# A change to a kernel

A Trainium2 kernel in raw Bass. Each change is traced through the code before it is run; then its result is given, and at the end why.

## The inputs

From the reference program:

~~~python
D_MODEL = 1024
BATCH = 1
SEQ = 128
DEPTH = 1
DEC_BATCH = 1
DEC_SEQ = 256
PAST_LEN = 128
GRID_W = 64
H_A = 8
DH_A = 64
D_A = H_A * DH_A
WIN_H_MAX = 8
WIN_W = 16
KEY_BLOCK_W = 2 * WIN_W
D_CONV = 512
CONV_W = 3
H_C = 4
DK_C = 128
DV_C = 128
D_CK = H_C * DK_C
D_CV = H_C * DV_C
CHUNK = 16
N_EXPERTS = 64
N_GROUPS = 8
EXPERTS_PER_GROUP = N_EXPERTS // N_GROUPS
TOPK_GROUPS = 4
TOP_K = 8
D_EXPERT = 256
D_SHARED = 256
ROUTED_SCALE = 2.5
N_MOD = 6
EPS = 1e-6
NEG_BIG = -1e30
LOG_FLOOR = 1e-30
SPLIT_SIZES = (D_A, D_A, D_A, D_CONV, D_CONV, D_CONV, D_CK, D_CK, D_CK, D_CV, D_CV, D_MODEL, D_MODEL, D_MODEL)
D_IN = 3 * D_A + 3 * D_CONV + 3 * D_CK + 2 * D_CV + 3 * D_MODEL
kernel_name = 'hybrid_diffusion_na_conv_hgrn2_moe_step'
~~~

The reference program's inputs, by name, type and shape:

~~~text
x_prompt: float32 [1, 128, 1024]
x_sample: float32 [1, 256, 1024]
cache_k: float32 [1, 1, 128, 8, 64]
cache_v: float32 [1, 1, 128, 8, 64]
state_hgrn: float32 [1, 1, 2, 4, 128, 128]
c: float32 [1, 1024]
c_ctx: float32 [1024]
norm1_g: float32 [1, 1024]
norm2_g: float32 [1, 1024]
w_ada: float32 [1, 1024, 6144]
b_ada: float32 [1, 6144]
w_in: float32 [1, 1024, 8704]
rpb: float32 [1, 8, 15, 31]
w_conv: float32 [1, 3, 512]
lb_fwd: float32 [1, 512]
lb_bwd: float32 [1, 512]
hgrn_norm_g: float32 [1, 512]
w_br_a: float32 [1, 512, 1024]
w_br_b: float32 [1, 512, 1024]
w_br_c: float32 [1, 512, 1024]
w_out: float32 [1, 1024, 1024]
w_router: float32 [1, 1024, 64]
b_router: float32 [1, 64]
w_gate: float32 [1, 64, 1024, 256]
w_up: float32 [1, 64, 1024, 256]
w_down: float32 [1, 64, 256, 1024]
w_sh_gate: float32 [1, 1024, 256]
w_sh_up: float32 [1, 1024, 256]
w_sh_down: float32 [1, 256, 1024]
final_norm_g: float32 [1024]
~~~

## The kernel

This version passes the check below. Parts that the changes do not touch are left out, as marked.

~~~python
from contextlib import ExitStack
import numpy as np
import concourse.bass as bass
from concourse import mybir
F32 = mybir.dt.float32
F32R = mybir.dt.float32r
I32 = mybir.dt.int32
U32 = mybir.dt.uint32
ALU = mybir.AluOpType
ACT = mybir.ActivationFunctionType
AX = mybir.AxisListType
P = 128
D = 1024
KD = D // P
NT = 3
T = NT * P
CTX = P
GRID_W = 64
NH, DH = 8, 64
HC = 4
WCH = 512
NE, TOPK, NG, TOPG = 64, 8, 8, 4
DE = 256
ROUTED_SCALE = 2.5
EPS = 1e-6
NEG_BIG = -1e30
LOG_FLOOR = 1e-30
LEVELS = (2, 4, 8, 16, 32, 64, 128)
LATE = ([("src", 1)] + [("br", i) for i in range(4)] + [("src", 2)] + [("br", i) for i in range(4, 8)])
LATE_LOW_AT = {4: [("src", 1), ("br", 0)], 5: [("br", 1)], 6: [("br", 2)], 7: [("br", 3)], 9: [("src", 2)],
               10: [("br", 4)], 12: [("br", 5)], 14: [("br", 6)], 16: [("br", 7)]}
CG = 32
HALF = P // 2
BIG0 = NE
RTAB = P
RPAD = RTAB + 8
UNITS_MAX = NE // 2 * 3
BODY = 12
PASSES = UNITS_MAX // BODY
BR_EARLY = 7
HO_BANK = (6, 4, 5)
SH_BANK = (4, 5, 0)
WS, XGS, AHEAD, GAHEAD = 4, 3, 4, 3
NOWHERE = 4096
TAIL_BANK = (0, 2, 6)
PT_BANK = (4, 6, 7)
K_ID, K_SEL, K_MASK, K_LEV, K_SCAN, K_TRI, K_ONE, K_R128, K_TOK, K_COL, K_T8, K_END, K_SUB = range(13)
K_W = [P, 2 * P, GRID_W, 7 * P, T, P, P, P, NT * 4, 2, NG * NG, 0, RTAB]
K_AT = [sum(K_W[:i]) for i in range(14)]
C_N1, C_N2, C_C, C_ADA, C_LB, C_CONV, C_HG = range(7)
C_W = [KD, KD, 2 * KD, 4 * KD, 2 * HC, 12, HC]
C_AT = [sum(C_W[:i]) for i in range(8)]
def shape_constants():
# ... lines 54 to 63 left out
    put(K_SCAN, np.tile((np.arange(T) % P != 0).astype(np.float32), (P, 1)))
# ... lines 65 to 68 left out
    put(K_R128, np.tile(p[None, :].astype(np.float32), (P, 1)))
# ... lines 70 to 74 left out
    put(K_SUB, np.tile(np.where(r < BIG0, r % 2 * HALF - 1, -1 - P * (r - BIG0))[None].astype(np.float32), (P, 1)))
    g = np.arange(NG)
    put(K_T8, np.tile((g[None, :] < g[:, None]).astype(np.float32).reshape(1, -1), (P, 1)))
    return k
IN_CHUNKS = ["v", "ic", "q", "k", "u", "gb", "gc", "qc", "zf", "zb", "oc"] + [f"g{n}" for n in range(6)]
TOK_CHUNKS = ("v", "ic")
ADA_IN = {name: 4 + n for n, name in enumerate(("qc", "zf", "zb", "oc", "g0", "g1", "g2", "g3"))}
ADA_PLACE = {c: n for n, c in enumerate((4, 5, 10, 11, 6, 7, 8, 9))}
EARLY = 4
STREAM = ([x for n, name in enumerate(IN_CHUNKS)
# ... lines 85 to 88 left out
SLOT_OF = {key: n for n, key in enumerate(STREAM)}
ISSUE = list(range(len(STREAM)))
# ... lines 91 to 93 left out
NSLOT = 3
SPLIT = ("q", "k", "u", "gb", "gc", "qc", "zf", "zb", "oc")
def projection_units():
    units = []
    for n in range(EARLY):
        units.append(("ada", n, 0))
    for c, name in enumerate(IN_CHUNKS):
        for j in range(NT if name in TOK_CHUNKS else 4):
            units.append((name, c, j))
            if j == 2 and name in ADA_IN:
                units.append(("ada", ADA_IN[name], 0))
    return units
UNITS = projection_units()
AFTER = {}
for _n, (_name, _c, _j) in enumerate(UNITS):
    AFTER[("ada", _c) if _name == "ada" else _name] = _n + 1
FOUR_BANKS = AFTER["zf"]
SPLIT_G = [n for n, (name, c, j) in enumerate(UNITS) if name[0] == "g" and name[1].isdigit()]
# ... lines 112 to 126 left out
        elif name not in TOK_CHUNKS and j % 2:
            s.append(("split", nxt, j // 2))
    return s
def schedule():
    s = [("csilu",), ("norm1",), ("unit", 0), ("xt", 0), ("modt", 0), ("unit", 1), ("xt", 1), ("modt", 1), ("mods", 0)]
    for k in range(KD):
        s.append(("vk", k))
        if k in (1, 2):
            s.append(("unit", k + 1))
        if k == 3:
            s += [("modt", 2), ("modt", 3), ("mods", 1), ("ic_split",), ("n_high",)]
    att = s_heads = 0
    fill = []
    for n, (name, c, j) in enumerate(UNITS):
        if n < EARLY:
            continue
        if n + 1 > AFTER["zb"]:
            if name == "ada":
                fill[-1] += unit_stages(n)
            else:
                fill.append(unit_stages(n))
            continue
        s += unit_stages(n)
        if n + 1 > AFTER["k"] and att <= NH and j % 2 == 0 and name != "ada":
            if att > 0:
                s.append(("probs_t", att - 1))
            if att < NH:
                s.append(("scores", att))
            att += 1
        elif att > 0 and j % 2 == 1 and name != "ada" and s_heads < att - 1:
            s.append(("values", s_heads))
            s_heads += 1
        if name == "zf":
            s.append(("conv", j))
        if n + 1 == AFTER["k"]:
            s.append(("cache",))
    stages = [(("gates",), 3), (("decays",), 1), (("sums",), 3), (("ops", 0), 1)]
    for i in range(16):
        stages += [(("level", i), 0 if i < 15 else 1), (("ops", i + 1) if i < 15 else ("carry",), 1 if i < 15 else 4)]
    for stage, n in stages:
        s += [stage] + sum(fill[:n], [])
        fill = fill[n:]
    assert not fill
    s += [("carry_t",), ("late_sig",), ("late_high", "src", 1), ("carry_products",), ("br", 0), ("br", 1), ("hout", 0), ("brm", 0), ("brm", 1),
          ("ho_sq", 0), ("ho_norm", 0), ("hout", 1), ("br", 2), ("ho_sq", 1), ("hout_t", 0), ("ho_norm", 1), ("hout", 2),
          ("br", 3), ("brm", 2), ("ho_sq", 2), ("ho_norm", 2), ("br", 4), ("brm", 3), ("hout_t", 1), ("br", 5), ("brm", 4),
          ("br", 6), ("brm", 5), ("hout_t", 2), ("brm", 6)]
    s += [("late_high", "br", 0), ("late_high", "br", 1), ("late_act", 0), ("late_act", 1), ("late_high", "br", 2),
          ("late_high", "br", 3), ("late_high", "src", 2)] + [("late_high", "br", i) for i in range(4, 7)]
    s += [("late_act", 2), ("gates_out",), ("late_high", "br", 7), ("branches",), ("mod2",), ("wout", 0, 0), ("wout", 0, 1), ("norm2", 0), ("wout", 1, 0),
          ("wout", 1, 1), ("norm2", 1), ("norm_t", 0), ("wout", 2, 0), ("norm_t", 1), ("wout", 2, 1),
          ("norm2", 2), ("route", 0), ("route", 1), ("sh_up", 0, 0, 1), ("norm_t", 2), ("route", 2), ("router",),
          ("rows", 0), ("sh_up", 0, 1, 4), ("rows", 1), ("sh_up", 0, 4, 7), ("counts",), ("rows", 2),
          ("sh_up", 0, 7, 8), ("sh_silu", 0), ("sh_up", 1, 0, 4), ("row",), ("table_t",), ("sh_up", 1, 4, 5), ("sh_hid", 0),
          ("table",), ("sh_up", 1, 5, 8), ("sh_silu", 1), ("index", 0), ("sh_hid", 1), ("index", 1), ("sh_up", 2, 0, 8),
          ("sh_silu", 2), ("sh_down", 0), ("index", 2), ("sh_down", 1), ("sh_hid", 2), ("sh_down", 2), ("index", 3)]
    return s
SCHEDULE = schedule()
assert SLOT_OF["sh", 0] % NSLOT == 0
assert [x for x in SCHEDULE if x[0] == "values"][-1][1] == NH - 1
def trunk(nc, x, consts, cols, b_gate, w_ada, w_in, w_br, w_out, rpb, cache_k, cache_v, state, w_router, b_router,
          w_sh_gate, w_sh_up, w_sh_down, w_gate, w_up, w_down, final_g, y, new_k, new_v, new_state):
    ada_rows = nc.dram_tensor("ada_rows", (P // CG, 2, 8 * WCH), F32, kind="Internal").ap()
    gate_rows = nc.dram_tensor("gate_rows", (4 * D,), F32, kind="Internal").ap()
    n2_rows = nc.dram_tensor("n2_rows", (T, D), F32, kind="Internal").ap()
    y_parts = nc.dram_tensor("y_parts", (T * TOPK, D), F32, kind="Internal").ap()
    with ExitStack() as ctx:
        def sb(name, shape, dt=F32):
            return ctx.enter_context(nc.sbuf_tensor(name, shape, dt))
        def sem(name):
            return ctx.enter_context(nc.semaphore(name))
        PS = ctx.enter_context(nc.psum_tensor("PS", [P, 8, 512], F32))
        K = sb("K", [P, K_AT[K_END]])
        C = sb("C", [P, C_AT[7]])
        kc = lambda i: K[:, K_AT[i]:K_AT[i] + K_W[i]]
        cc = lambda i: C[:, C_AT[i]:C_AT[i] + C_W[i]]
        ident = kc(K_ID)
# ... lines 204 to 206 left out
        def with_rounded(name, shape, n):
            with nc.sbuf_tensor(name + "_r", [P, n], F32R) as r:
                pass
            return sb(name, shape), r
# ... lines 211 to 219 left out
        def cut(t, at, shape, names="abcd"):
            n = int(np.prod(shape))
            v = t[:, at:at + n]
            if len(shape) == 1:
                return v
            ax = names[:len(shape)]
            return v.rearrange("p (" + " ".join(ax) + ") -> p " + " ".join(ax), **dict(zip(ax[:-1], shape[:-1])))
        G = cut(bigB, 0, (24, T))
        X = cut(bigB, 0, (NT, D))
        XN = cut(bigB, 3072, (NT, D))
        ADA = bigB[:, 6144:8192]
        EARLY_W = [bigB[:, 9216:13312], bigB[:, 13312:17408], bigB[:, 17408:21504], bigD[:, 0:4096]]
        pair = sel[:, :, 0]
        NHI = cut(bigB_r, 0, (KD, T))
        NLO = cut(nT_r, 0, (KD, T))
        WHI = cut(bigB_r, 3072, (2, KD, 256))
        WLO = cut(bigA_r, 0, (NSLOT, KD, 512))
        NHI2 = cut(bigC_r, 0, (KD, T))
        GHI = [cut(bigC_r, 3072, (KD, P)), cut(bigB_r, 12288, (KD, P))]
        ICH = cut(bigB_r, 13824, (KD, WCH))
        CK = bigB[:, 8192:8704]
        CKO = bigB[:, 8704:9216]
        ATT = 9216
        Q = cut(bigB, ATT, (4, T))
        KT = cut(bigB, ATT + 1536, (4, T))
        V = cut(bigB, ATT + 3072, (NT, 512))
        E = cut(bigB, ATT, (2, 768))
        QX = bigB[:, ATT + 1536:ATT + 2304]
        KX = bigB[:, ATT + 2304:ATT + 3072]
        KH = cut(bigB, ATT, (4, HC, P))
        KHT = cut(bigB, ATT + 2048, (4, HC, P))
        ST2 = cut(bigB, ATT, (2, HC, P))
        XH = cut(bigB, ATT, (NT, D))
        T1 = OQ = bigB[:, ATT + 3072:ATT + 3584]
        FG = bigB[:, ATT + 3584:ATT + 4608]
        UU = cut(bigB, 13824, (4, T))
        AT_ = cut(bigB, 13824, (HC, NT, P))
        OCT = UU
        GB = cut(bigB, 15360, (4, T))
        GC = cut(bigB, 16896, (4, 388))
        ZP = cut(bigB, 18448, (4, 388))
        KEY = cut(bigB, 16896, (2, HC, T))
        QC = cut(bigB, 20000, (HC, T))
        Z = cut(bigB, 21536, (2, HC, T))
        ADA_T = [bigB[:, 7168:7680], bigB[:, 7680:8192]]
        BIAS = cut(bigC, 0, (2, 2, T))
        CV = bigC[:, 1536:2048]
        CKT = cut(bigC, 2048, (4, P))
        SB = cut(bigC, 2560, (3, T))
        PR = cut(bigC, 3712, (3, T))
        PT = cut(bigC, 4864, (3, 2 * P))
        PTC = bigC[:, 5632:5760]
        EB = Z[:, :, :, CTX:T]
        STC = cut(bigC, 2048, (2, HC, P))
        OS = [bigC[:, 3072 + 512 * m:3584 + 512 * m] for m in range(NT)]
        MODP = cut(bigC, 5632, (2, 4, 2 * KD))
        ST = cut(bigC, 4608, (2, HC, P))
        GBC = cut(bigC, 0, (2, 2, D))
        csil_flat = csil[:, :, :].rearrange("p k c -> p (k c)")
        GRC = cut(csil_flat, 0, (8, 16))
        BGC = csil_flat[:, 128:144]
        SRC_H = [None, cut(nT_r, 0, (4, T)), cut(nT_r, 4 * T, (4, T))]
        SRC_L = [None, cut(bigB_r, 15360, (4, T)), cut(bigB_r, 13824, (4, T))]
        BRH = [cut(bigB_r, 16896 + 1024 * i, (4, 2 * P)) for i in range(7)] + [cut(bigB_r, 15360, (4, 2 * P))]
        IC = cut(bigD, 0, (NT, 512))
        OG = cut(bigD, 1536, (HC, T))
        OA = cut(bigD, 3072, (4, T))
        WSLOT = [bigB[:, 0:6144], bigA[:, 6144:12288], bigA[:, 0:6144], bigB[:, 13824:19968]]
        GU_W = [w[:, 0:4096].rearrange("p (g k n) -> p g k n", g=2, k=KD) for w in WSLOT]
        DN_W = [w[:, 4096:6144].rearrange("p (k n) -> p k n", k=2) for w in WSLOT]
# ... lines 290 to 292 left out
        XG = [bigB[:, 19968:20992], bigB[:, 20992:22016], nT_flat[:, 0:D]]
        HID = cut(bigB, 8192, (2, DE))
        HT = cut(bigB, 8704, (2, 2, P))
        HTH = cut(bigB_r, 8704, (2, 2, P))
        HTL = cut(bigB_r, 12288, (2, 2, P))
        DNH = [cut(bigC_r, 0, (2, D)), cut(bigD_r, 0, (2, D))]
        DNL = [cut(bigB_r, 4096, (2, D)), cut(bigA_r, 10240, (2, D))]
        SHO = [bigC[:, 0:D], bigC[:, D:2 * D], nT_flat[:, 2 * D:3 * D]]
        XT = cut(bigB, 6144, (2, KD, P))
        YS = cut(bigB, 22016, (2, D))
        HS = cut(bigB, 24064, (2, DE))
        WR = cut(bigD, 0, (KD, NE))
        BR = bigD[:, 512:576]
        SG = cut(bigD, 576, (NT, NE))
        SE = cut(bigD, 768, (NT, NE))
        SM = cut(bigD, 960, (NT, NE))
        MK = cut(bigD, 1152, (NT, NE))
        WW = cut(bigD, 1344, (NT, NE))
        M8 = cut(bigD, 1536, (NT, NG, 8))
        GB8 = cut(bigD, 1728, (NT, 8))
        CNT, BIG, END, STA, EON, TMP = (bigD[:, 2112 + 64 * i:2176 + 64 * i] for i in range(6))
        NSM, NBG, STS, STB, RC = (bigD[:, 1536 + 64 * i:1600 + 64 * i] for i in range(5))
        RK = cut(bigD, 1856, (NT, NE))
        TE = cut(bigC, 4864, (7, P))
        TER = cut(bigD, 3808, (NT, P))
        TAB = cut(bigD_r, 2496, (NT, RPAD, 3))
        POSR = cut(bigC, 4864, (NT, RPAD))
        GS = cut(bigD, 4160, (NT, NG))
        GK = cut(bigD, 4184, (NT, NG))
        T8 = cut(bigD, 4208, (NT, 8))
        WSUM = bigD[:, 4232:4235]
        SUBC = bigD[:, 4280:4280 + RTAB]
        RHS = cut(bigD_r, 4408, (2, 2, NT, 4))
        OH = cut(bigC_r, 4096, (2, NT, P))
        WC = bigD[:, 4260:4260 + BODY]
        NCNT = bigD[:, 4272:4273]
        IDX = sb("IDX", [P, BODY, 2], I32)
        ROW = sb("ROW", [1, RTAB + 4], I32)
        YG = ([cut(bigA, i, (2, D)) for i in (0, 2048, 6144, 8192)]
              + [cut(bigB, i, (2, D)) for i in (0, 2048, 6144, 13824, 15872, 19968)]
              + [cut(nT_flat, D, (2, D)), cut(bigD, 2048, (2, D))])
        OHT = cut(bigC, 4096, (2, NT, P))
        ACC = nT_flat[:, 0:D]
        TOKF = small[:, 92:94]
        SHG = cut(bigA, 0, (KD, 2 * DE))
        SHD = cut(bigA, 4096, (2, D))
        YN = XH
# ... lines 340 to 343 left out
        in_cache = sem("cache_then_shared_down_loaded")
# ... lines 345 to 443 left out
        sg_ready = sem("shared_gate_up")
        ss_done = sem("shared_silu")
        sh_hid = sem("shared_hidden")
        sht_ready = sem("shared_hidden_t")
        sht_taken = sem("shared_hidden_t_taken")
        shd_ready = sem("shared_down")
        sho_done = sem("shared_out")
        sh_added = sem("shared_added")
        gu_loaded = [sem(f"gate_up_loaded_{i}") for i in range(WS)]
# ... lines 453 to 456 left out
        gathered = [sem(f"gathered_{i}") for i in range(XGS)]
        xg_t = sem("gathered_t")
        xt_done = sem("gathered_t_taken")
        gu_ready = sem("gate_up_products")
        silu_done = sem("silu")
# ... lines 462 to 475 left out
        def arrived(eng, key):
            n = SLOT_OF[key]
            eng.wait_ge(loaded[n % NSLOT], 16 * (n // NSLOT + 1))
        def slot(key):
            return ring[:, SLOT_OF[key] % NSLOT, :]
        def bank_of(n):
            return 4 + UNITS[n][2] if UNITS[n][0] == "v" else n % (4 if n >= FOUR_BANKS else 2)
        def br_bank(i):
            return (2, 3, 0, 1)[i % 4] if i < KD else (4, 5, 2, 3, 0, 1)[(i - KD) % 6]
        def late_part(key):
            kind, i = key
            if kind == "src":
                return (GB, OCT)[i - 1], SRC_H[i], SRC_L[i]
            cols = slice(i % 4 * 2 * P, (i % 4 + 1) * 2 * P)
            at = SLOT_OF["br", 1 + i // 4] % NSLOT * 4096
            whole, low = (t[:, at:at + 4096].rearrange("p (k n) -> p k n", k=4) for t in (bigA, bigA_r))
            return whole[:, :, cols], BRH[i], low[:, :, cols]
        def free_after(eng, key):
            src, i = key
            if src == "ada":
                eng.wait_ge(unit_ready, AFTER[("ada", i)])
            elif src == "in":
                eng.wait_ge(unit_ready, AFTER[IN_CHUNKS[i]])
            elif src == "br":
                eng.wait_ge(br_ready, KD * (i + 1))
            elif src == "out":
                eng.wait_ge(wo_ready, 2 * NT)
        def half_of(name, half):
            c = IN_CHUNKS.index(name)
            w = slot(("in", c)).rearrange("p (k n) -> p k n", k=KD)
            cols = slice(half * 256, (half + 1) * 256)
            return w[:, :, cols], WLO[:, SLOT_OF["in", c] % NSLOT, :, cols], 2 * SPLIT.index(name) + half
        def gate_unit(n):
            _, c, j = UNITS[n]
            w = slot(("in", c)).rearrange("p (k n) -> p k n", k=KD)
            cols = slice(j * P, (j + 1) * P)
            return w[:, :, cols], WLO[:, SLOT_OF["in", c] % NSLOT, :, cols], SPLIT_G.index(n)
        def unit_count(eng):
            eng.wait_ge(row_done, 1)
            return eng.value_load(ROW[0:1, RTAB:RTAB + 1], min_val=1, max_val=UNITS_MAX)
        @block.sync
        def _(sp):
# ... lines 518 to 522 left out
            for n in ISSUE:
# ... lines 524 to 555 left out
                elif src == "sh":
                    sp.dma_start(SHG[:, :, 0:DE], w_sh_gate.rearrange("(p k) n -> p k n", k=KD)).then_inc(sh_loaded, 16)
                    sp.dma_start(SHG[:, :, DE:2 * DE], w_sh_up.rearrange("(p k) n -> p k n", k=KD)).then_inc(sh_loaded, 16)
                else:
                    sp.dma_start(SHD,
# ... lines 561 to 577 left out
            def number(r):
                return sp.value_load(ROW[0:1, bass.ds(r, 1)], min_val=0, max_val=NE - 1)
            def gate_up_of(r, q):
                e = number(r)
                flat = lambda a: a[bass.ds(e, 1)].rearrange("o p n -> p (o n)")
                sp.dma_start(WSLOT[q][:, 0:KD * DE], flat(wg)).then_inc(gu_loaded[q], 16)
                sp.dma_start(WSLOT[q][:, KD * DE:2 * KD * DE], flat(wu)).then_inc(gu_loaded[q], 16)
            def down_of(r, q):
                e = number(r)
                sp.dma_start(WSLOT[q][:, 2 * KD * DE:], wd[bass.ds(e, 1)].rearrange("o p n -> p (o n)")).then_inc(dn_loaded[q], 16)
            def columns(turn2, s):
                return [(turn2 + (BIG0 + s), s)] if s < 2 else [(turn2, 2), (turn2 + 1, 3)]
# ... lines 590 to 598 left out
            with sp.If(units >= 4):
                sp.wait_ge(gu_ready, 1)
                gate_up_of(BIG0 + 2, 0)
            with sp.Fori(0, PASSES) as pas:
                with sp.If(pas * BODY + 4 <= units):
                    for p in range(BODY):
                        i = pas * BODY + (1 + p)
                        with sp.If(i + 4 <= units):
                            sp.wait_ge(gu_ready, i + 1)
                            for r, q in columns(pas * 8 + (p + 4) // 3 * 2, (p + 4) % 3):
                                gate_up_of(r, q)
                        with sp.If(i + 3 <= units):
                            sp.wait_ge(dn_ready, i)
                            for r, q in columns(pas * 8 + (p + 3) // 3 * 2, (p + 3) % 3):
                                down_of(r, q)
            sp.wait_ge(gu_ready, units)
            sp.wait_ge(sh_added, NT)
            sp.wait_ge(added, 2)
# ... lines 617 to 627 left out
        def _(act):
            chain = [0]
            def link(ins):
                chain[0] += 1
                ins.then_inc(act_order, 1)
                act.wait_ge(act_order, chain[0])
            act.dma_start(X, x.rearrange("(m p) d -> p m d", p=P)).then_inc(in_x, 16)
            for ev in SCHEDULE:
                st = ev[0]
                if st == "csilu":
                    act.wait_ge(in_cols, 16)
                    act.wait_ge(zeroed, 1)
                    nc.scalar.activation(csil[:, :, 0:2].rearrange("p k v -> p v k"),
                                         cc(C_C).rearrange("p (v k) -> p v k", v=2), ACT.Silu).then_inc(csil_ready, 1)
                elif st == "norm1":
                    act.wait_ge(in_x, 32)
# ... lines 644 to 793 left out
                elif st == "late_sig":
                    act.wait_ge(unit_taken, len(UNITS))
                    nc.scalar.activation(G[:, 0:8, :], G[:, 0:8, :], ACT.Sigmoid).then_inc(late_done, 1)
                    nc.scalar.activation(OG, OG, ACT.Silu).then_inc(late_done, 1)
                elif st == "hout":
                    m = ev[1]
# ... lines 800 to 884 left out
                elif st == "table":
                    act.wait_ge(pr_ready, 2)
                    nc.scalar.activation(TAB[:, :, 0:RTAB, 1], PS[:, 6, 0:T].rearrange("p (m r) -> p m r", m=NT), ACT.Copy).then_inc(rt_sig, 1)
                    nc.scalar.activation(TAB[:, :, 0:RTAB, 0], PS[:, 7, 0:T].rearrange("p (m r) -> p m r", m=NT), ACT.Copy).then_inc(rt_sig, 1)
                elif st == "sh_silu":
                    m = ev[1]
                    act.wait_ge(sg_ready, m + 1)
                    if m >= 2:
                        act.wait_ge(sh_hid, m - 1)
                    nc.scalar.activation(HS[:, m % 2, :], PS[:, SH_BANK[m], 0:DE], ACT.Silu).then_inc(ss_done, 1)
                elif st == "sh_down":
                    m = ev[1]
                    act.wait_ge(sht_ready, m + 1)
                    nc.scalar.activation(HT[:, m % 2, :, :], PS[:, 3, 0:2 * P].rearrange("p (k t) -> p k t", k=2), ACT.Copy).then_inc(sht_taken, 1)
                    act.wait_ge(shd_ready, m + 1)
                    nc.scalar.activation(SHO[m].rearrange("p (a n) -> p a n", a=2), PS[:, 1:3, :], ACT.Copy).then_inc(sho_done, 1)
            def take_xt(r, b):
                act.wait_ge(xg_t, r + 1)
                nc.scalar.activation(XT[:, b, :, :].rearrange("p (a k) t -> p a (k t)", a=2), PS[:, 0:2, :], ACT.Copy).then_inc(xt_done, 1)
            def silu(r, b):
                act.wait_ge(gu_ready, r + 1)
                nc.scalar.activation(HS[:, b, :], PS[:, 2 + b, 0:DE], ACT.Silu).then_inc(silu_done, 1)
            units = unit_count(act)
            take_xt(0, 0)
            take_xt(1, 1)
            silu(0, 0)
            def down_high(turn, s):
                act.wait_ge(dn_loaded[s], 16 * turn)
                nc.scalar.activation(DNH[s], DN_W[s], ACT.Copy).then_inc(dn_high, 1)
            act.wait_ge(sh_added, NT - 1)
            down_high(1, 0)
            def step(i, p):
                act.wait_ge(gu_ready, i)
                with act.If(i + 2 <= units):
                    take_xt(i + 1, p % 2)
                act.wait_ge(ht_ready, i)
                nc.scalar.activation((HTH if p % 3 < 2 else HT)[:, p % 2, :, :], PS[:, 5, 0:2 * P].rearrange("p (k t) -> p k t", k=2),
                                     ACT.Copy).then_inc(ht_done, 1)
                with act.If(i + 1 <= units):
                    if (p + 1) % 3 < 2:
                        down_high(pas * 4 + ((p + 1) // 3 + 1), (p + 1) % 3)
                    act.wait_ge(hid_done, i)
                    silu(i, (1 + p) % 2)
# ... lines 928 to 939 left out
        def _(pool):
            chain = [0]
            def link(ins):
                chain[0] += 1
                ins.then_inc(pool_order, 1)
                pool.wait_ge(pool_order, chain[0])
# ... lines 946 to 966 left out
            def gather(u, p):
                pool.wait_ge(idx_done, u + 1)
                pool.sem_inc(rows_go, 1)
                pool.indirect_dma_start(XG[p % XGS], None, n2_rows,
                                        bass.IndirectOffsetOnAxis(ap=IDX[:, p % BODY, 0:1], axis=0),
                                        bounds_check=T - 1, oob_is_err=False).then_inc(gathered[p % XGS], 16)
            pool.wait_ge(br_ready, 3 * KD)
            link(nc.gpsimd.memset(bigB[:, 19968:22016], 0.0))
# ... lines 975 to 979 left out
            gather(2, 2)
            pool.wait_ge(xg_t, 1)
            gather(GAHEAD, GAHEAD)
            pool.wait_ge(gate_out, 48)
            for m in range(NT):
                pool.wait_ge(sho_done, m + 1)
                link(nc.gpsimd.tensor_tensor(SHO[m], SHO[m], GBC[:, 1, min(m, 1), :], ALU.mult))
                nc.gpsimd.tensor_tensor(XH[:, m, :], XH[:, m, :], SHO[m], ALU.add).then_inc(sh_added, 1)
            pool.wait_ge(out_done, 96)
            units = unit_count(pool)
            def step(i, p):
                with pool.If(i + 1 + GAHEAD <= units):
                    pool.wait_ge(xg_t, i + 1)
                    gather(i + GAHEAD, 1 + p + GAHEAD)
                with pool.If(i + 2 <= units):
# ... lines 995 to 1009 left out
        def _(dve):
            chain = [0]
            def link(ins):
                chain[0] += 1
                ins.then_inc(dve_order, 1)
                dve.wait_ge(dve_order, chain[0])
            def rsqrt_fix(ms, root, r, t):
                link(nc.vector.reciprocal(r, root))
                link(nc.vector.tensor_tensor(t, r, r, ALU.mult))
                link(nc.vector.tensor_tensor(t, t, ms, ALU.mult))
                link(nc.vector.tensor_scalar(t, t, -0.5, 1.5, ALU.mult, ALU.add))
                link(nc.vector.tensor_tensor(r, r, t, ALU.mult))
            def one_hots(turn2, s, b):
                halves = [(0, P, BIG0 + s)] if s < 2 else [(0, HALF, 0), (HALF, P, 1)]
                for h, (lo, hi, at) in enumerate(halves):
                    place = POSR[:, :, bass.ds(turn2 + at, 1)].broadcast_to([P, NT, hi - lo])
                    slots = kc(K_R128)[:, lo:hi].unsqueeze(1).broadcast_to([P, NT, hi - lo])
                    nc.vector.tensor_tensor(OH[:, b, :, lo:hi], slots, place, ALU.is_equal)
                    ins = nc.vector.tensor_copy(RHS[:, b, h, :, 1:4],
                                                TAB[:, :, bass.ds(turn2 + at, 1), :].rearrange("p m o c -> p m (o c)").bitcast(F32))
                ins.then_inc(oh_done, 1)
            def take_index(u, p, s):
                dve.wait_ge(ix_ready, u + 1)
                for h, (lo, hi) in enumerate([(0, P)] if s < 2 else [(0, HALF), (HALF, P)]):
                    ix = PS[lo:hi, 4, 4 * h:4 * h + 4]
                    nc.vector.tensor_reduce(WC[lo:hi, p:p + 1], ix[:, 2:4], AX.X, ALU.add)
                    ins = nc.vector.tensor_scalar(IDX[lo:hi, p, :], ix[:, 0:2], float(NOWHERE), None, ALU.add)
                ins.then_inc(idx_done, 1)
            def modulate(k0):
# ... lines 1039 to 1048 left out
                if k0 > 0:
                    dve.wait_ge(n_ready, KD)
                    dve.wait_ge(dve_order, chain[0])
            def mod_columns(which, ks, norm, cnt, src):
                n = ks.stop - ks.start
                b = cc(C_ADA).rearrange("p (s k) -> p s k", s=4)
                for s in range(2):
                    link(nc.vector.tensor_tensor(modc[:, which + s, :, ks], src[:, s, :, ks],
                                                 b[:, which + s, ks].unsqueeze(1).broadcast_to([P, 2, n]), ALU.add))
                link(nc.vector.tensor_scalar(modc[:, which + 1, :, ks], modc[:, which + 1, :, ks], 1.0, None, ALU.add))
                nc.vector.tensor_tensor(modc[:, which + 1, :, ks], modc[:, which + 1, :, ks],
                                        norm[:, ks].unsqueeze(1).broadcast_to([P, 2, n]), ALU.mult).then_inc(mod_ready, 1)
                dve.wait_ge(mod_ready, cnt)
            def take_level(i):
                dve.wait_ge(lev_ready, i + 1)
                if i == 0:
                    dve.wait_ge(zeroed, 3)
                if i > 0:
                    dve.wait_ge(lev_taken, i)
                mask = levmask[:, i % 8, :] if i % 8 < 7 else ident.bitcast(U32)
                for hh in range(2):
                    ins = nc.vector.copy_predicated(AT_[:, 2 * (i // 8) + hh, :, :], mask.unsqueeze(1).broadcast_to([P, NT, P]),
                                                    PS[:, 6 + hh, 0:T].rearrange("p (m t) -> p m t", m=NT))
                ins.then_inc(lev_taken, 1)
            def late_lows(i):
                for key in LATE_LOW_AT.get(i, ()):
                    whole, high, low = late_part(key)
                    dve.wait_ge(late_high, LATE.index(key) + 1)
                    nc.vector.tensor_tensor(low, whole, high.bitcast(F32), ALU.subtract).then_inc(late_low, 1)
            lows = []
            def low_part():
                w, low, i = gate_unit(lows.pop(0))
                dve.wait_ge(ghi_done, i + 1)
                nc.vector.tensor_tensor(low, w, GHI[i % 2].bitcast(F32), ALU.subtract).then_inc(glo_done, 1)
            dve.sem_inc(hid_done, 1)
            dve.sem_inc(ys_done, 1)
            for ev in SCHEDULE:
# ... lines 1086 to 1193 left out
                elif st == "ops":
# ... lines 1195 to 1202 left out
                    if l < 7:
                        L = LEVELS[l]
# ... lines 1205 to 1434 left out
                elif st == "index":
                    r = ev[1]
                    take_index(r, r, r % 3)
                    if r + 2 < AHEAD:
                        one_hots((r + 2) // 3 * 2, (r + 2) % 3, r % 2)
                elif st == "sh_hid":
                    m = ev[1]
                    dve.wait_ge(ss_done, m + 1)
                    if m >= 2:
                        dve.wait_ge(sht_ready, m - 1)
                    nc.vector.tensor_tensor(HID[:, m % 2, :], HS[:, m % 2, :], PS[:, SH_BANK[m], DE:2 * DE], ALU.mult).then_inc(sh_hid, 1)
            def hidden(r, b):
                dve.wait_ge(silu_done, r + 1)
                nc.vector.tensor_tensor(HID[:, b, :], HS[:, b, :], PS[:, 2 + b, DE:2 * DE], ALU.mult).then_inc(hid_done, 1)
            one_hots(AHEAD // 3 * 2, AHEAD % 3, AHEAD % 2)
            take_index(AHEAD, AHEAD, AHEAD % 3)
            hidden(0, 0)
            units = unit_count(dve)
            def down_low(nth, s):
                dve.wait_ge(dn_high, nth)
                nc.vector.tensor_tensor(DNL[s], DN_W[s], DNH[s].bitcast(F32), ALU.subtract).then_inc(dn_low, 1)
            down_low(1, 0)
            def hidden_low(i, p):
                if p % 3 < 2:
                    dve.wait_ge(ht_done, i)
                    nc.vector.tensor_tensor(HTL[:, p % 2, :, :], PS[:, 5, 0:2 * P].rearrange("p (k t) -> p k t", k=2),
                                            HTH[:, p % 2, :, :].bitcast(F32), ALU.subtract).then_inc(dn_low, 1)
            two = lambda a: a.rearrange("p (a n) -> p a n", a=2)
            gate = lambda m: GBC[:, 1, min(m, 1), :]
            def two_rows(m, c):
                dve.wait_ge(y_back[4 * m + c], 32 if 4 * m + c < EARLY else 16)
                link(nc.vector.tensor_tensor(ACC, YG[4 * m + c][:, 0, :], YG[4 * m + c][:, 1, :], ALU.add))
            def one_row(m, c, r):
                dve.wait_ge(y_back[4 * m + c], 32 if 4 * m + c < EARLY else 16)
                link(nc.vector.tensor_tensor(ACC, ACC, YG[4 * m + c][:, r, :], ALU.add))
            def residual(m):
                dve.wait_ge(part_ready, m + 1)
                link(nc.vector.tensor_tensor(two(ACC), PS[:, TAIL_BANK[m]:TAIL_BANK[m] + 2, :], two(ACC), ALU.add))
                link(nc.vector.tensor_tensor(ACC, ACC, gate(m), ALU.mult))
                nc.vector.tensor_tensor(XH[:, m, :], XH[:, m, :], ACC, ALU.add).then_inc(h2_done, 1)
                dve.wait_ge(h2_done, m + 1)
            def final_norm(m):
                col = lambda i: small[:, i + m:i + m + 1]
                dve.wait_ge(ssq2, NT + m + 1)
                nc.vector.tensor_scalar(col(4), col(0), 1.0 / D, EPS, ALU.mult, ALU.add).then_inc(ms2, 1)
                dve.wait_ge(ms2, NT + m + 1)
                dve.wait_ge(root2, NT + m + 1)
                rsqrt_fix(col(4), col(8), col(12), col(24))
                nc.vector.scalar_tensor_tensor(YN[:, m, :], XH[:, m, :], col(12), FG, ALU.mult, ALU.mult).then_inc(fin_done, 1)
# ... lines 1484 to 1506 left out
            def weigh(i, p):
                dve.wait_ge(dn_ready, i)
                dve.wait_ge(scat[p % 2], pas * (16 * BODY // 2) + (scat0 + 16 * (p // 2)))
                nc.vector.tensor_scalar(YS[:, p % 2, :].rearrange("p (a n) -> p a n", a=2), PS[:, 6:8, :],
                                        WC[:, p:p + 1], None, ALU.mult).then_inc(ys_done, 1)
            in_loop = chain[0]
            def step(i, p):
# ... lines 1514 to 1524 left out
                with dve.Else():
# ... lines 1526 to 1533 left out
                    ins.then_inc(oht_done, 1)
                    dve.wait_ge(xg_t, i)
                    two_rows(0, 0)
                    one_row(0, 1, 0)
# ... lines 1538 to 1546 left out
        def _(pe):
            mm = nc.tensor.matmul
            def product(out, lhs, rhs, n):
                for k in range(n):
                    last = mm(out, lhs(k), rhs(k), start=(k == 0), stop=(k == n - 1))
                return last
            def index(u, s, b):
                pe.wait_ge(oh_done, u + 1)
                if not isinstance(u, int) or u > 0:
                    pe.wait_ge(idx_done, u)
                halves = 1 if s < 2 else 2
                for m in range(NT):
                    last = mm(PS[:, 4, 0:4 * halves], OH[:, b, m, :], RHS[:, b, 0:halves, m, :], start=(m == 0), stop=(m == NT - 1))
                last.then_inc(ix_ready, 1)
            for ev in SCHEDULE:
                st = ev[0]
                if st == "norm1":
                    pass
                elif st == "unit":
# ... lines 1566 to 1588 left out
                    else:
# ... lines 1590 to 1630 left out
                        else:
                            product(PS[:, bank, 0:T], lambda k: w[:, k, j * P:(j + 1) * P], lambda k: nT[:, k, :], KD).then_inc(unit_ready, 1)
                elif st == "modt":
                    c = ev[1]
# ... lines 1635 to 1761 left out
                elif st in ("br", "branches"):
                    for i in range(BR_EARLY, 24) if st == "branches" else (ev[1],):
# ... lines 1764 to 1778 left out
                        if br == 0:
                            product(out, lambda k: w[:, k, j * P:(j + 1) * P], lambda k: OA[:, k, :], 4).then_inc(br_ready, 1)
                            continue
                        piece = (i - KD) // 2
                        _, high, low = late_part(("br", piece))
                        pe.wait_ge(late_low, LATE.index(("src", br)) + 1)
                        pe.wait_ge(late_low, LATE.index(("br", piece)) + 1)
                        cols = slice(j % 2 * P, (j % 2 + 1) * P)
                        for k in range(4):
# ... lines 1788 to 1833 left out
                elif st == "counts":
                    pe.wait_ge(mask_ready, 1)
                    for m in range(NT):
                        lhs = [ones] * m + [kc(K_TRI)]
                        last = product(PS[:, 6, m * NE:(m + 1) * NE], lambda k: lhs[k], lambda k: MK[:, k, :], m + 1)
                    product(PS[:, 7, 0:NE], lambda k: ones, lambda k: MK[:, k, :], NT).then_inc(pos_ready, 1)
                elif st == "row":
                    pe.wait_ge(tab_ready, 1)
                    mm(PS[0:1, 1, 0:RTAB], NCNT, ident, start=True, stop=True)
                    mm(PS[0:1, 1, RTAB:2 * RTAB], RC[:, 0:1], ident, start=True, stop=True).then_inc(pr_ready, 1)
                elif st == "table_t":
                    pe.wait_ge(n2_rowed, 2 * NT)
# ... lines 1846 to 1859 left out
                elif st == "sh_up":
# ... lines 1861 to 1867 left out
                    if k1 == KD:
                        last.then_inc(sg_ready, 1)
                elif st == "index":
                    if ev[1] == 0:
                        pe.wait_ge(sh_hid, 1)
                    index(ev[1], ev[1] % 3, ev[1] % 2)
                elif st == "sh_down":
                    m = ev[1]
                    pe.wait_ge(n2_ready, NT)
                    pe.wait_ge(n2_rowed, 2 * NT)
                    pe.wait_ge(sh_hid, m + 1)
                    if m > 0:
                        pe.wait_ge(sht_taken, m)
                    if m == 0:
                        pe.wait_ge(in_cache, 48)
                    for k in range(2):
                        last = nc.tensor.transpose(PS[:, 3, k * P:(k + 1) * P], HID[:, m % 2, k * P:(k + 1) * P], ident)
                    last.then_inc(sht_ready, 1)
                    pe.wait_ge(sht_taken, m + 1)
                    if m > 0:
                        pe.wait_ge(sho_done, m)
                    for hf in range(2):
                        last = product(PS[:, 1 + hf, :], lambda k: HT[:, m % 2, k, :], lambda k: SHD[:, k, hf * 512:(hf + 1) * 512], 2)
                    last.then_inc(shd_ready, 1)
            def transposes(turn, b):
                pe.wait_ge(gathered[b], 16 * turn)
                for k in range(KD):
                    last = nc.tensor.transpose(PS[:, k // 4, k % 4 * P:(k % 4 + 1) * P], XG[b][:, k:D:KD], ident)
                last.then_inc(xg_t, 1)
            def gate_up(u, turn, p, ks):
                b, s = p % 2, p % 3
                if 0 in ks:
                    pe.wait_ge(gu_loaded[s], 32 * turn)
                    if s == 2:
                        pe.wait_ge(gu_loaded[3], 32 * turn)
                    pe.wait_ge(xt_done, u + 1)
                for k in ks:
                    first, stop = k == 0, k == KD - 1
                    if s < 2:
                        last = mm(PS[:, 2 + b, :], XT[:, b, k, :], GU_W[s][:, :, k, :], start=first, stop=stop)
                    else:
                        mm(PS[0:HALF, 2 + b, :], XT[:, b, k, 0:HALF], GU_W[2][:, :, k, :], start=first, stop=stop)
                        last = mm(PS[HALF:P, 2 + b, :], XT[:, b, k, HALF:P], GU_W[3][:, :, k, :], start=first, stop=stop)
                if KD - 1 in ks:
                    last.then_inc(gu_ready, 1)
            def down(turn, p):
                b, s = p % 2, p % 3
                if s < 2:
                    pe.wait_ge(dn_low, pas * (BODY // 3 * 4) + 2 * (p // 3 * 2 + p % 3 + 1))
                    for hf in range(2):
                        cols, out = slice(hf * 512, (hf + 1) * 512), PS[:, 6 + hf, :]
                        for k in range(2):
                            mm(out, HTH[:, b, k, :], DNH[s][:, k, cols], start=(k == 0), stop=False)
                            mm(out, HTL[:, b, k, :], DNH[s][:, k, cols], start=False, stop=False)
                            last = mm(out, HTH[:, b, k, :], DNL[s][:, k, cols], start=False, stop=(k == 1))
                    last.then_inc(dn_ready, 1)
                    return
                pe.wait_ge(dn_loaded[2], 16 * turn)
                pe.wait_ge(dn_loaded[3], 16 * turn)
                for hf in range(2):
                    cols = slice(hf * 512, (hf + 1) * 512)
                    for k in range(2):
                        mm(PS[0:HALF, 6 + hf, :], HT[:, b, k, 0:HALF], DN_W[2][:, k, cols], start=(k == 0), stop=(k == 1))
                        last = mm(PS[HALF:P, 6 + hf, :], HT[:, b, k, HALF:P], DN_W[3][:, k, cols], start=(k == 0), stop=(k == 1))
                last.then_inc(dn_ready, 1)
            pe.wait_ge(sho_done, NT)
            transposes(1, 0)
            pe.wait_ge(xt_done, 1)
            transposes(1, 1)
            index(AHEAD, AHEAD % 3, AHEAD % 2)
            gate_up(0, 1, 0, range(KD))
            units = unit_count(pe)
            def hidden_t(i, p):
                pe.wait_ge(hid_done, i + 1)
                for k in range(2):
                    last = nc.tensor.transpose(PS[:, 5, k * P:(k + 1) * P], HID[:, p % 2, k:DE:2], ident)
                last.then_inc(ht_ready, 1)
            def loaded_rows(m, c, first, stop):
                i = 4 * m + c
                pe.wait_ge(y_back[i], 32 if i < EARLY else 16)
                for r in range(2):
                    for hf in range(2):
                        last = mm(PS[:, TAIL_BANK[m] + hf, :], ident, YG[i][:, r, hf * 512:(hf + 1) * 512],
                                  start=(first and r == 0), stop=(stop and r == 1))
                return last
            def kept_rows(m, first, stop):
                for b in range(2):
                    for hf in range(2):
                        last = mm(PS[:, TAIL_BANK[m] + hf, :], OHT[:, b, m, :], YS[:, b, hf * 512:(hf + 1) * 512],
                                  start=(first and b == 0), stop=(stop and b == 1))
                return last
            def last_sums(i):
                pe.wait_ge(oht_done, 1)
                pe.wait_ge(ys_done, i + 1)
                kept_rows(0, True, False)
                loaded_rows(0, 3, False, True).then_inc(part_ready, 1)
                kept_rows(1, True, False)
                loaded_rows(1, 0, False, False)
                loaded_rows(1, 1, False, True).then_inc(part_ready, 1)
                kept_rows(2, True, False)
                loaded_rows(2, 2, False, False)
                loaded_rows(2, 3, False, True).then_inc(part_ready, 1)
            def finish_unit(i, p):
                pe.wait_ge(ht_done, i)
                pe.wait_ge(ys_done, i)
                down(pas * 4 + (p // 3 + 1), p)
            def step(i, p):
                with pe.If(i + 1 <= units):
                    turn = pas * 4 + ((1 + p) // 3 + 1)
                    with pe.If(i + 2 <= units):
                        pe.wait_ge(xt_done, i + 1)
                        transposes(pas * (BODY // XGS) + ((2 + p) // XGS + 1), (2 + p) % XGS)
                    pe.wait_ge(hid_done, i)
# ... lines 1981 to 1995 left out
_OUTS = [("y", (T, D)), ("new_k", (P, 512)), ("new_v", (P, 512)), ("new_state", (2, HC, P, P))]
def kernel(**inputs):
# ... lines 1998 to 2008 left out
    first = w_ada[:, 0:2 * D].reshape(D, 2, P, 2, 4).transpose(0, 3, 1, 4, 2).reshape(D, 2 * D)
    w_ada = np.concatenate([first, w_ada[:, 2 * D:]], 1)
    arrays = {
# ... lines 2012 to 2014 left out
        "b_gate": np.tile(np.concatenate([b_ada[2], b_ada[5]])[None], (2, 1)),
# ... lines 2016 to 2035 left out
    args = [nc.dram_tensor(f"in_{k}", v.shape, mybir.dt.from_np(v.dtype), kind="ExternalInput").ap() for k, v in arrays.items()]
    outs = [nc.dram_tensor(f"out_{k}", shape, F32, kind="ExternalOutput").ap() for k, shape in _OUTS]
# ... lines 2038 to 2044 left out
~~~

## The check

Each version is built for the chip and then run in the instruction-level simulator with its race detector on. The run must end, and the outputs must be finite and agree with the reference within bounds. A version can fail by a data race, a semaphore race, a deadlock, NaN or inf, wrong values, a read of memory that it has not written, or a refusal by the build. The simulator fills memory that was never written with NaN and refuses most reads of bytes that still belong to an earlier tile.

## Change 1, to the kernel above

~~~diff
--- before.py
+++ after.py
@@ -179,7 +179,8 @@
           ("rows", 0), ("sh_up", 0, 1, 4), ("rows", 1), ("sh_up", 0, 4, 7), ("counts",), ("rows", 2),
           ("sh_up", 0, 7, 8), ("sh_silu", 0), ("sh_up", 1, 0, 4), ("row",), ("table_t",), ("sh_up", 1, 4, 5), ("sh_hid", 0),
           ("table",), ("sh_up", 1, 5, 8), ("sh_silu", 1), ("index", 0), ("sh_hid", 1), ("index", 1), ("sh_up", 2, 0, 8),
-          ("sh_silu", 2), ("sh_down", 0), ("index", 2), ("sh_down", 1), ("sh_hid", 2), ("sh_down", 2), ("index", 3)]
+          ("sh_silu", 2), ("sh_down", 0), ("index", 2), ("sh_hid", 2), ("first_t",), ("sh_down", 1), ("first_gu",), ("sh_down", 2),
+          ("index", 3)]
     return s
 SCHEDULE = schedule()
 assert SLOT_OF["sh", 0] % NSLOT == 0
@@ -631,6 +632,12 @@
                 chain[0] += 1
                 ins.then_inc(act_order, 1)
                 act.wait_ge(act_order, chain[0])
+            def take_xt(r, b):
+                act.wait_ge(xg_t, r + 1)
+                nc.scalar.activation(XT[:, b, :, :].rearrange("p (a k) t -> p a (k t)", a=2), PS[:, 0:2, :], ACT.Copy).then_inc(xt_done, 1)
+            def silu(r, b):
+                act.wait_ge(gu_ready, r + 1)
+                nc.scalar.activation(HS[:, b, :], PS[:, 2 + b, 0:DE], ACT.Silu).then_inc(silu_done, 1)
             act.dma_start(X, x.rearrange("(m p) d -> p m d", p=P)).then_inc(in_x, 16)
             for ev in SCHEDULE:
                 st = ev[0]
@@ -895,19 +902,16 @@
                 elif st == "sh_down":
                     m = ev[1]
                     act.wait_ge(sht_ready, m + 1)
-                    nc.scalar.activation(HT[:, m % 2, :, :], PS[:, 3, 0:2 * P].rearrange("p (k t) -> p k t", k=2), ACT.Copy).then_inc(sht_taken, 1)
+                    nc.scalar.activation(HT[:, m % 2, :, :], PS[:, 5, 0:2 * P].rearrange("p (k t) -> p k t", k=2), ACT.Copy).then_inc(sht_taken, 1)
                     act.wait_ge(shd_ready, m + 1)
-                    nc.scalar.activation(SHO[m].rearrange("p (a n) -> p a n", a=2), PS[:, 1:3, :], ACT.Copy).then_inc(sho_done, 1)
-            def take_xt(r, b):
-                act.wait_ge(xg_t, r + 1)
-                nc.scalar.activation(XT[:, b, :, :].rearrange("p (a k) t -> p a (k t)", a=2), PS[:, 0:2, :], ACT.Copy).then_inc(xt_done, 1)
-            def silu(r, b):
-                act.wait_ge(gu_ready, r + 1)
-                nc.scalar.activation(HS[:, b, :], PS[:, 2 + b, 0:DE], ACT.Silu).then_inc(silu_done, 1)
+                    nc.scalar.activation(SHO[m].rearrange("p (a n) -> p a n", a=2), PS[:, 6:8, :], ACT.Copy).then_inc(sho_done, 1)
+                elif st == "first_t":
+                    take_xt(0, 0)
+                elif st == "first_gu":
+                    act.wait_ge(sh_hid, NT)
+                    silu(0, 0)
             units = unit_count(act)
-            take_xt(0, 0)
             take_xt(1, 1)
-            silu(0, 0)
             def down_high(turn, s):
                 act.wait_ge(dn_loaded[s], 16 * turn)
                 nc.scalar.activation(DNH[s], DN_W[s], ACT.Copy).then_inc(dn_high, 1)
@@ -1448,6 +1452,7 @@
                 nc.vector.tensor_tensor(HID[:, b, :], HS[:, b, :], PS[:, 2 + b, DE:2 * DE], ALU.mult).then_inc(hid_done, 1)
             one_hots(AHEAD // 3 * 2, AHEAD % 3, AHEAD % 2)
             take_index(AHEAD, AHEAD, AHEAD % 3)
+            dve.wait_ge(sht_ready, NT)
             hidden(0, 0)
             units = unit_count(dve)
             def down_low(nth, s):
@@ -1558,6 +1563,27 @@
                 for m in range(NT):
                     last = mm(PS[:, 4, 0:4 * halves], OH[:, b, m, :], RHS[:, b, 0:halves, m, :], start=(m == 0), stop=(m == NT - 1))
                 last.then_inc(ix_ready, 1)
+            def transposes(turn, b):
+                pe.wait_ge(gathered[b], 16 * turn)
+                for k in range(KD):
+                    last = nc.tensor.transpose(PS[:, k // 4, k % 4 * P:(k % 4 + 1) * P], XG[b][:, k:D:KD], ident)
+                last.then_inc(xg_t, 1)
+            def gate_up(u, turn, p, ks):
+                b, s = p % 2, p % 3
+                if 0 in ks:
+                    pe.wait_ge(gu_loaded[s], 32 * turn)
+                    if s == 2:
+                        pe.wait_ge(gu_loaded[3], 32 * turn)
+                    pe.wait_ge(xt_done, u + 1)
+                for k in ks:
+                    first, stop = k == 0, k == KD - 1
+                    if s < 2:
+                        last = mm(PS[:, 2 + b, :], XT[:, b, k, :], GU_W[s][:, :, k, :], start=first, stop=stop)
+                    else:
+                        mm(PS[0:HALF, 2 + b, :], XT[:, b, k, 0:HALF], GU_W[2][:, :, k, :], start=first, stop=stop)
+                        last = mm(PS[HALF:P, 2 + b, :], XT[:, b, k, HALF:P], GU_W[3][:, :, k, :], start=first, stop=stop)
+                if KD - 1 in ks:
+                    last.then_inc(gu_ready, 1)
             for ev in SCHEDULE:
                 st = ev[0]
                 if st == "norm1":
@@ -1875,41 +1901,25 @@
                     m = ev[1]
                     pe.wait_ge(n2_ready, NT)
                     pe.wait_ge(n2_rowed, 2 * NT)
-                    pe.wait_ge(sh_hid, m + 1)
+                    pe.wait_ge(sh_hid, max(m + 1, 2))
                     if m > 0:
                         pe.wait_ge(sht_taken, m)
                     if m == 0:
                         pe.wait_ge(in_cache, 48)
                     for k in range(2):
-                        last = nc.tensor.transpose(PS[:, 3, k * P:(k + 1) * P], HID[:, m % 2, k * P:(k + 1) * P], ident)
+                        last = nc.tensor.transpose(PS[:, 5, k * P:(k + 1) * P], HID[:, m % 2, k * P:(k + 1) * P], ident)
                     last.then_inc(sht_ready, 1)
                     pe.wait_ge(sht_taken, m + 1)
                     if m > 0:
                         pe.wait_ge(sho_done, m)
                     for hf in range(2):
-                        last = product(PS[:, 1 + hf, :], lambda k: HT[:, m % 2, k, :], lambda k: SHD[:, k, hf * 512:(hf + 1) * 512], 2)
+                        last = product(PS[:, 6 + hf, :], lambda k: HT[:, m % 2, k, :], lambda k: SHD[:, k, hf * 512:(hf + 1) * 512], 2)
                     last.then_inc(shd_ready, 1)
-            def transposes(turn, b):
-                pe.wait_ge(gathered[b], 16 * turn)
-                for k in range(KD):
-                    last = nc.tensor.transpose(PS[:, k // 4, k % 4 * P:(k % 4 + 1) * P], XG[b][:, k:D:KD], ident)
-                last.then_inc(xg_t, 1)
-            def gate_up(u, turn, p, ks):
-                b, s = p % 2, p % 3
-                if 0 in ks:
-                    pe.wait_ge(gu_loaded[s], 32 * turn)
-                    if s == 2:
-                        pe.wait_ge(gu_loaded[3], 32 * turn)
-                    pe.wait_ge(xt_done, u + 1)
-                for k in ks:
-                    first, stop = k == 0, k == KD - 1
-                    if s < 2:
-                        last = mm(PS[:, 2 + b, :], XT[:, b, k, :], GU_W[s][:, :, k, :], start=first, stop=stop)
-                    else:
-                        mm(PS[0:HALF, 2 + b, :], XT[:, b, k, 0:HALF], GU_W[2][:, :, k, :], start=first, stop=stop)
-                        last = mm(PS[HALF:P, 2 + b, :], XT[:, b, k, HALF:P], GU_W[3][:, :, k, :], start=first, stop=stop)
-                if KD - 1 in ks:
-                    last.then_inc(gu_ready, 1)
+                elif st == "first_t":
+                    pe.wait_ge(sh_hid, NT)
+                    transposes(1, 0)
+                elif st == "first_gu":
+                    gate_up(0, 1, 0, range(KD))
             def down(turn, p):
                 b, s = p % 2, p % 3
                 if s < 2:
@@ -1930,12 +1940,10 @@
                         mm(PS[0:HALF, 6 + hf, :], HT[:, b, k, 0:HALF], DN_W[2][:, k, cols], start=(k == 0), stop=(k == 1))
                         last = mm(PS[HALF:P, 6 + hf, :], HT[:, b, k, HALF:P], DN_W[3][:, k, cols], start=(k == 0), stop=(k == 1))
                 last.then_inc(dn_ready, 1)
-            pe.wait_ge(sho_done, NT)
-            transposes(1, 0)
             pe.wait_ge(xt_done, 1)
             transposes(1, 1)
             index(AHEAD, AHEAD % 3, AHEAD % 2)
-            gate_up(0, 1, 0, range(KD))
+            pe.wait_ge(sho_done, NT)
             units = unit_count(pe)
             def hidden_t(i, p):
                 pe.wait_ge(hid_done, i + 1)
~~~

### Trace

1. The hunks, in order.
 - SCHEDULE: the tail becomes `("sh_down", 0), ("index", 2), ("sh_hid", 2), ("first_t",), ("sh_down", 1), ("first_gu",), ("sh_down", 2), ("index", 3)`.
 - ACT: `take_xt` and `silu` are defined before the loop. `sh_down` reads bank 5 (was 3) and banks 6:8 (were 1:3). `first_t` runs `take_xt(0, 0)`; `first_gu` waits `sh_hid` NT and runs `silu(0, 0)`. Both calls leave the section after the loop.
 - DVE: `sht_ready >= NT` is added before `hidden(0, 0)`.
 - PE: `transposes` and `gate_up` are defined earlier. `sh_down` waits `max(m + 1, 2)` and uses banks 5, 6, 7. `first_t` and `first_gu` are added. `sho_done >= NT` moves behind `transposes(1, 1)` and `index(AHEAD, ...)`.

2. Bank 5. `SH_BANK = (4, 5, 0)`, so bank 5 holds gate/up of m=1, read by ACT `sh_silu` 1 and DVE `sh_hid` 1. Could the m=0 transpose overwrite it? The wait for m=0 is now max(1,2)=2. The second `sh_hid` increment is the DVE read itself, which followed `ss_done >= 2`. Both readers are finished. For m=1 and m=2, `pe.wait_ge(sht_taken, m)` covers the previous ACT read of bank 5.

3. Banks 6 and 7. The latest earlier readers printed are the ACT `table` copies of `PS[:, 6, 0:T]` and `PS[:, 7, 0:T]`. Are they over before the m=0 products? In ACT's order `table` comes before `sh_silu` 1, and the Trainium skill's PSUM page calls the ScalarE queue strict FIFO. A data path exists too: `one_hots` copies TAB into RHS and increments `oh_done`, and PE `index` 0 waits `oh_done >= 1` before `sh_down` 0. DVE's wait on `rt_sig` is in an unprinted line, but the TAB read there is unchanged and needs both channels. The `counts` results in banks 6 and 7 were consumed before `table_t` refilled those banks. Between m values, `sho_done >= m` orders the ACT copy-out.

4. Banks 0 and 1 at `first_t`. Bank 0 holds gate/up of m=2. `pe.wait_ge(sh_hid, NT)` requires 3, so DVE's read and, through `ss_done >= 3`, ACT's read are complete. Bank 1 last held the `row` product. The old code overwrote bank 1 at `sh_down` 0 after only `sh_hid >= 1`; `first_t` comes later with stronger waits, so row's reader has at least as much cover. `sh_down` no longer touches bank 1, so `take_xt` reading 0:2 beside `sh_down` 1 in banks 5 to 7 shares no bank.

5. Bank 2 at `first_gu`. `gate_up(0, 1, 0, range(KD))` has b=0, s=0 and writes `PS[:, 2, :]`. The old `sh_down` 0 wrote bank 2 earlier than this, and the new one does not use it. Its readers are `silu(0, 0)` after `gu_ready >= 1` and `hidden(0, 0)` after `silu_done >= 1`, serial with each other. `sh_down` 2 runs alongside in banks 5 to 7.

6. SBUF buffers shared with the shared expert. HS[0] was written for m=2 and read by `sh_hid` 2. `silu(0, 0)` overwrites it after `act.wait_ge(sh_hid, NT)`. HID[0] holds m=2 until PE transposes it; the added `dve.wait_ge(sht_ready, NT)` waits for the third transpose before `hidden(0, 0)` writes. HID[0] for m=2 is itself guarded by `sht_ready >= m - 1 = 1`, that is, the m=0 transpose. XT[0] is bigB 6144:7168; HID starts at 8192, XH at 9216 and WSLOT[0] ends at 6144, so nothing live among the printed views overlaps it.

7. Could the reordering deadlock? By engine:
 - PE: index 0, index 1, sh_up 2, `sh_down` 0 (needs `sh_hid` 2), index 2, `first_t`, `sh_down` 1, `first_gu`, `sh_down` 2, index 3.
 - DVE's own order is unchanged: index 0, `sh_hid` 1, index 1, index 2, `sh_hid` 2, index 3. `sh_hid` 1 needs `ss_done` 2 and index 0, both available before `sh_down` 0.
 - `sh_hid` 2 needs `ss_done` 3, from ACT's `sh_silu` 2, which precedes ACT's `sh_down` 0, and `sht_ready` 1 from PE. Index 2 on PE precedes `first_t`, so DVE can reach it.
 - ACT: `sh_down` 0, then `xg_t >= 1` from `first_t`, then `sh_down` 1, then `gu_ready >= 1`, then `sh_down` 2. The same sequence as PE's.
 No cycle appears among these.

8. Pool and `gathered[0]`. `first_t` needs `gathered[0] >= 16`, from gather 0, which needs `idx_done >= 1`. Gather 2 follows and needs `idx_done` 3, available after index 2. Pool then meets `xg_t >= 1` and `gather(3, 3)` needs `idx_done` 4; PE gets to index 3 without Pool's shared additions. XG[0] is refilled only after `xg_t`, so the transposes have read it. Pool's lines before gather 2 are left out; nothing printed makes them wait for `sho_done`.

9. SP and `gu_loaded[0] >= 32`. `first_gu` now sits ahead of `sh_down` 2. If SP held the slot 0 load until the shared down products, this would hang. WSLOT[0] is bigB 0:6144, away from SHG and SHD in bigA 0:6144, so only slot 2 has a reason for such a wait. The issuing lines are left out and cannot be settled. The printed refill `sp.wait_ge(gu_ready, 1)` then `gate_up_of(BIG0 + 2, 0)` protects the earlier read of slot 0.

10. After the loop. `pe.wait_ge(xt_done, 1)` precedes `transposes(1, 1)` over banks 0 and 1. DVE's `take_index(AHEAD, ...)` needs `ix_ready` 5, from the PE index placed before `sho_done`; `sht_ready` 3 was already issued by then. Then `sho_done >= NT` stands before any later `down` into banks 6 and 7 and any `hidden_t` into bank 5; reaching 3 implies `sht_taken` 3. Bank 3 is first taken by the unit 1 gate_up, later still. ACT's `take_xt(1, 1)` finds `xg_t` 2.

11. Counts and names. `xg_t`, `xt_done`, `gu_ready` and `silu_done` each get unit 0's increment once, unit 1's later, on the same engine, so totals are unchanged. `hid_done` begins at 1 from `dve.sem_inc` and reaches 2 as before. The moved helpers use neither `pas` nor `units`. Operands stay legal: ACT reads PSUM, PE writes one bank per matmul, and the `PS[:, 6:8, :]` copy has the shape of the old one.

12. Weighing: no fault is found on printed lines. The riskiest new access is the m=0 transpose into bank 5, closed by `pe.wait_ge(sh_hid, max(m + 1, 2))`; next is HID[0], closed by `dve.wait_ge(sht_ready, NT)`. The remaining doubt is the unprinted SP load order. The forecast is that the version passes.

Verdict before the run: it passes the check (chance of passing: 87 in 100).

### Result

The version passed the check. It also gave the right result on a Trainium2 chip.

## Why change 1 passed

A near version failed with a data race:

~~~text
PsumBankConflict: PSUM bank conflict (core 0): PE WRITE(PS) and the earlier Activation READ(PS) both use PSUM bank 5, partitions 0-31, and nothing orders them: the earlier instruction is Activation instruction #292 and engine PE is only synchronized with Activation instructions through #291.
Prior Instruction I-1868 : ACT Activation wait:S[shared_gate_up]>=2 out=[dt.float32@bigB_set+24320:[[24608, 128], [1, 256]]] in=[dt.float32@PS_set+2560:[[4096, 128], [1, 256]], 0, 1, 0] func=ActivationFunctionType.Silu  update:S[shared_silu]++1
[cut]
~~~

From that version to this one:

~~~diff
--- before.py
+++ after.py
@@ -180,5 +180,5 @@
           ("sh_up", 0, 7, 8), ("sh_silu", 0), ("sh_up", 1, 0, 4), ("row",), ("table_t",), ("sh_up", 1, 4, 5), ("sh_hid", 0),
           ("table",), ("sh_up", 1, 5, 8), ("sh_silu", 1), ("index", 0), ("sh_hid", 1), ("index", 1), ("sh_up", 2, 0, 8),
-          ("sh_silu", 2), ("sh_down", 0), ("index", 2), ("first_t",), ("sh_down", 1), ("sh_hid", 2), ("first_gu",), ("sh_down", 2),
+          ("sh_silu", 2), ("sh_down", 0), ("index", 2), ("sh_hid", 2), ("first_t",), ("sh_down", 1), ("first_gu",), ("sh_down", 2),
           ("index", 3)]
     return s
@@ -1902,5 +1902,5 @@
                     pe.wait_ge(n2_ready, NT)
                     pe.wait_ge(n2_rowed, 2 * NT)
-                    pe.wait_ge(sh_hid, m + 1)
+                    pe.wait_ge(sh_hid, max(m + 1, 2))
                     if m > 0:
                         pe.wait_ge(sht_taken, m)
@@ -1917,5 +1917,5 @@
                     last.then_inc(shd_ready, 1)
                 elif st == "first_t":
-                    pe.wait_ge(sh_hid, NT - 1)
+                    pe.wait_ge(sh_hid, NT)
                     transposes(1, 0)
                 elif st == "first_gu":
~~~

The deciding rule comes from the message and the Trainium skill's PSUM page: two engines may not use one PSUM bank on the same partitions unordered. The change moves the shared expert's transposes from bank 3 to bank 5, and `SH_BANK = (4, 5, 0)` puts the m=1 gate/up product in bank 5.

The line that keeps this right is `pe.wait_ge(sh_hid, max(m + 1, 2))`. The second `sh_hid` increment is DVE's read of bank 5, issued after `dve.wait_ge(ss_done, m + 1)` with m=1, so ACT's silu read is complete too.

The near version had `pe.wait_ge(sh_hid, m + 1)`, which is 1 at m=0 and, of the shared gate/up products in `SH_BANK`, covers only bank 4's readers. Its message fits. ACT #292, `I-1868`, waits `shared_gate_up` >= 2 and reads PS+2560, which is 5 × 512, bank 5. It writes bigB+24320, which is 24064 + 256, `HS[1]`. PE was synchronized only through #291. The PE writer is cut from the message; it is likely the m=0 transpose in `sh_down`.

In the kernel before the change the wait of 1 was enough for this pair, because the transposes went to `PS[:, 3, ...]`, outside `SH_BANK`.

The trace in hindsight. Step 2 decided it: "The wait for m=0 is now max(1,2)=2", with both bank 5 readers traced to it.

Step 4 has false words: "after only `sh_hid >= 1`". The old m=0 branch also waited `n2_ready` NT, `n2_rowed` 2 * NT and `in_cache` 48. Its conclusion about bank 1 stands, since PE runs `first_t` after that branch.

Step 3's consumption of the counts, step 8's Pool start and step 9's SP load order rested on left-out lines; 8 and 9 said so. The passing run settles that none of them hangs or races in the simulator, and the chip run also ended with the right result.

To carry over. When a PSUM scratch product moves to a bank that another product used, list every engine reading that product and check that the writer's waits, at the first trip's value, cover each of those reads.
